# A change to a kernel

A Trainium2 kernel in Tile. Each change is traced through the code before it is run; then its result is given, and at the end why.

## The inputs

From the reference program:

~~~python
D_MODEL = 1024
BATCH = 1
SEQ = 512
DEPTH = 2
N_A_LAYERS = DEPTH // 2
N_B_LAYERS = DEPTH - N_A_LAYERS
EPS = 1e-6
GDN_HEADS = 6
GDN_DK = 128
GDN_DV = 128
GDN_QK_W = GDN_HEADS * GDN_DK
GDN_V_W = GDN_HEADS * GDN_DV
CONV_K = 4
CHUNK = 64
SWA_HEADS = 12
SWA_KV_HEADS = 2
SWA_DH = 64
SWA_GROUP = SWA_HEADS // SWA_KV_HEADS
SWA_Q_W = SWA_HEADS * SWA_DH
KV_W = SWA_KV_HEADS * SWA_DH
WINDOW = 128
SWA_BLOCK = 128
ROPE_THETA = 500000.0
ROT_DIM = SWA_DH // 4
MEM_LEN = 256
MEM_HEADS = 4
MEM_DH = 64
MEM_W = MEM_HEADS * MEM_DH
D_MIX = GDN_V_W + MEM_W
GDN_IN = 2 * GDN_QK_W + 2 * GDN_V_W + 2 * GDN_HEADS + MEM_W
SWA_IN = SWA_Q_W + MEM_W
D_FF = -(-8 * D_MODEL // (3 * 256)) * 256
kernel_name = "yoco_gdn_swa_sink_memory_trunk"
_drawn_inputs = setup_inputs
def setup_inputs(seed: int = 0) -> dict:
    key = jax.random.key(seed)
    ks = jax.random.split(key, 24)
    f32 = jnp.float32
    def dense(k, shape, fan_in):
        return jax.random.normal(k, shape, f32) * (fan_in ** -0.5)
    def gain(k, shape):
        return 1.0 + 0.02 * jax.random.normal(k, shape, f32)
    x = jax.random.normal(ks[0], (BATCH, SEQ, D_MODEL), f32)
    mem = jax.random.normal(ks[1], (BATCH, MEM_LEN, D_MODEL), f32)
    positions = (jnp.arange(SEQ, dtype=jnp.int32)[None, :]
                 + jax.random.randint(ks[2], (BATCH, 1), 0, 4096, dtype=jnp.int32))
    dt0 = jnp.exp(jax.random.uniform(ks[15], (N_A_LAYERS, GDN_HEADS), f32,
                                     math.log(1e-3), math.log(1e-1)))
    return {
        "x": x,
        "mem": mem,
        "positions": positions,
        "ln_mix": gain(ks[3], (DEPTH, D_MODEL)),
        "ln_ffn": gain(ks[4], (DEPTH, D_MODEL)),
        "ln_mem": gain(ks[5], (D_MODEL,)),
        "w_mem_kv": dense(ks[6], (DEPTH, D_MODEL, 2 * MEM_W), D_MODEL),
        "w_out": dense(ks[7], (DEPTH, D_MIX, D_MODEL), D_MIX),
        "w_gate_up": dense(ks[8], (DEPTH, D_MODEL, 2 * D_FF), D_MODEL),
        "w_down": dense(ks[9], (DEPTH, D_FF, D_MODEL), D_FF),
        "gdn_w_in": dense(ks[10], (N_A_LAYERS, D_MODEL, GDN_IN), D_MODEL),
        "gdn_conv": dense(ks[11], (N_A_LAYERS, CONV_K, 2 * GDN_QK_W + GDN_V_W), CONV_K),
        "gdn_A_log": jnp.log(jax.random.uniform(ks[12], (N_A_LAYERS, GDN_HEADS), f32, 1.0, 16.0)),
        "gdn_dt_bias": dt0 + jnp.log(-jnp.expm1(-dt0)),
        "gdn_norm": gain(ks[13], (N_A_LAYERS, GDN_DV)),
        "swa_w_q": dense(ks[14], (N_B_LAYERS, D_MODEL, SWA_IN), D_MODEL),
        "swa_sinks": 0.5 * jax.random.normal(ks[16], (N_B_LAYERS, SWA_HEADS), f32),
        "ln_kv": gain(ks[17], (D_MODEL,)),
        "w_kv": dense(ks[18], (D_MODEL, 2 * KV_W), D_MODEL),
        "ln_final": gain(ks[19], (D_MODEL,)),
    }
def setup_inputs(seed=0):
    import zlib
    import numpy as np
    out = dict(_drawn_inputs(seed))
    spreads = {}
    factors = {'ln_mix': 3.149,
     'ln_ffn': 2.978,
     'ln_mem': 8.0,
     'gdn_norm': 4.822,
     'swa_sinks': 47.444,
     'ln_kv': 8.0,
     'ln_final': 7.98}
    for name, (base, spread) in spreads.items():
        noise = np.random.default_rng([zlib.crc32(name.encode()), seed]).standard_normal(out[name].shape)
        drawn = base * np.exp(spread * noise) if base else spread * noise
        out[name] = jnp.asarray(drawn.astype(out[name].dtype))
    for name, factor in factors.items():
        out[name] = (out[name] * factor).astype(out[name].dtype)
    return out
~~~

## The kernel

This version passes the check below. Parts that the changes do not touch are left out, as marked.

~~~python
import math
from contextlib import ExitStack, contextmanager
import numpy as np
import concourse.bass as bass
import concourse.tile as tile
from concourse import mybir
F32 = mybir.dt.float32
F32R = mybir.dt.float32r
I32 = mybir.dt.int32
AF = mybir.ActivationFunctionType
ALU = mybir.AluOpType
AX = mybir.AxisListType
PSUM = bass.MemoryType.PSUM
DRAM = bass.MemoryType.DRAM
P = 128
T = 512
D = 1024
KD = D // P
H = 6
NC = 4
NH = H * NC
ML = 256
DFF = 2816
FT = DFF // P
EPS = 1e-6
NEG = -1e30
BASE = 32
NB = P // BASE
LN_EXP = "natural_log_exp_and_others"
SILU_SIN = "silu_and_others"
G_MIX, G_FFN, G_MEM, G_KV, G_FIN = (0, 8), (16, 24), 32, 40, 48
G_CONV = 56
G_GDN = G_CONV + 18 * 4
G_N = G_GDN + 1
C_ID, C_U, C_ONE, C_CAUS, C_BAND = 0, 128, 256, 384, 512
C_SEL, C_INV, C_SIGN = 768, 780, 781
C_N = 782
INV_FREQ = [float.fromhex(s) for s in (
    "0x1.0000000000000p+0", "0x1.8d275e0000000p-3", "0x1.3411900000000p-5", "0x1.ddee9c0000000p-8",
    "0x1.72ba440000000p-10", "0x1.1f91f00000000p-12", "0x1.be21880000000p-15", "0x1.5a0f4e0000000p-17")]
SHUFFLE = list(range(8, 16)) + list(range(8)) + list(range(16, 32))
def _pieces(value, bits, n):
    out = []
    for _ in range(n - 1):
        q = 2.0 ** (math.floor(math.log2(abs(value))) - bits + 1)
        p = math.floor(value / q) * q
        out.append(p)
        value -= p
    out.append(float(np.float32(value)))
    return out
def constants():
# ... lines 52 to 62 left out
    for p in range(P):
        if p % 64 < 16:
            c[p, C_INV] = INV_FREQ[p % 8]
            c[p, C_SIGN] = -1.0 if p % 64 < 8 else 1.0
    return c
class Builder:
    def __init__(self, tc, a):
        self.tc, self.nc, self.a = tc, tc.nc, a
        self.n = 0
        self.table, self.table_ins, self.table_users = None, None, []
    def t(self, pool, shape, dtype=F32, tag=None, bufs=None, name=None):
        self.n += 1
        nm = f"{name or tag}_{self.n}"
        kw = {}
        if tag is not None:
            kw["tag"] = tag
        if bufs is not None:
            kw["bufs"] = bufs
        return pool.tile(shape, dtype, name=nm, **kw)
    @contextmanager
    def banks(self, **bufs):
        with self.tc.tile_pool(name="ps", bufs=1, space=PSUM, reuse_waits="tile") as pool:
            self.pp, self.pbufs = pool, bufs
            yield
    def bank(self, tag, shape=(P, T)):
        return self.t(self.pp, list(shape), F32, tag, self.pbufs[tag])
    def nosync(self, ins, after):
        self.tc.add_manual_dep(
            ins, after.name,
            mybir.DependencyInfo(mybir.DependencyClass.NoSync, mybir.DependencyReason.DATA),
            reason="order of activations")
    def use(self, table):
        if self.table == table:
            return
        pre = self.nc.scalar.preload_act_table_set(table).ins
        if self.table_ins is not None:
            self.nosync(pre, self.table_ins)
        for u in self.table_users:
            self.nosync(pre, u)
        self.table, self.table_ins, self.table_users = table, pre, []
    def fn(self, out, in_, func, **kw):
        ins = self.nc.scalar.activation(out, in_, func, **kw).ins
        self.nosync(ins, self.table_ins)
        self.table_users.append(ins)
        return ins
    def copy(self, out, in_, **kw):
        self.copied = self.nc.scalar.activation(out, in_, AF.Copy, **kw).ins
    def square(self, out, in_):
        return self.nc.scalar.activation(out, in_, AF.Square).ins
    def mm(self, out, lhsT, rhs, start=True, stop=True):
        self.nc.tensor.matmul(out, lhsT, rhs, start=start, stop=stop)
    def tr(self, out, in_):
        k = in_.shape[0]
        self.nc.tensor.transpose(out, in_, self.ident[:k, :k])
    def tt(self, eng, out, a, b, op):
        return eng.tensor_tensor(out=out, in0=a, in1=b, op=op).ins
    def stt(self, out, in0, scalar, in1, op0, op1):
        self.nc.vector.scalar_tensor_tensor(out=out, in0=in0, scalar=scalar, in1=in1, op0=op0, op1=op1)
    def ts(self, out, in0, s1, op0, s2=None, op1=None):
        kw = {} if op1 is None else {"op1": op1}
        self.nc.vector.tensor_scalar(out=out, in0=in0, scalar1=s1, scalar2=s2, op0=op0, **kw)
    def pair(self, pool, tag=None, bufs=None):
        if tag is None:
            tag, bufs = "", KD
        return tuple(self.t(pool, [P, T], F32R, tag + p, bufs) for p in "hl")
    def split(self, src, hi, lo, eng=None):
        self.copy(hi, src)
        self.tt(eng or self.nc.vector, lo, src, hi.bitcast(F32), ALU.subtract)
    def split_gain(self, src, gain, hi, lo):
        self.copy(hi, src, scale=gain)
        self.stt(lo, src, gain, hi.bitcast(F32), ALU.mult, ALU.subtract)
    def load(self, src, pool=None, bufs=2):
        raw = self.t(pool or self.wpool, [P, D], F32, "wraw", bufs)[:, :src.shape[1]]
        self.nc.sync.dma_start(raw, src)
        return raw
    def weight(self, src, eng=None, raw=None, parts=1):
        raw = self.load(src) if raw is None else raw
        n = raw.shape[1]
        hi = self.t(self.wpool, [P, D], F32R, "whi", 3)[:, :n]
        lo = self.t(self.wpool, [P, D], F32R, "wlo", 3)[:, :n]
        for i in range(parts):
            s = slice(i * n // parts, (i + 1) * n // parts)
            self.split(raw[:, s], hi[:, s], lo[:, s], eng or self.weng)
        return hi, lo
    def mm3(self, ps, w, k, act, start, stop):
        (wh, wl), (ah, al) = w, act
        s = slice(k * P, (k + 1) * P)
        self.mm(ps, wh[:, s], ah, start, False)
        self.mm(ps, wh[:, s], al, False, False)
        self.mm(ps, wl[:, s], ah, False, stop)
    def project(self, src, acts, tag="pj", order=range(KD)):
        w = self.weight(src)
        ps = self.bank(tag)
        for n, k in enumerate(order):
            self.mm3(ps, w, k, acts[k], n == 0, n == KD - 1)
        return ps
    def rsqrt(self, out, in_, mean, eps=None):
        self.fn(out, in_, AF.Ln, scale=1.0 / mean, bias=self.eps if eps is None else eps)
        self.fn(out, out, AF.Exp, scale=-0.5)
    def rstd_of(self, tiles, pool, out, eng=None, after=None):
        acc = None
        for x in tiles:
            sq = self.t(pool, [P, x.shape[1]], F32, "sq", 4)
            ins = self.square(sq, x)
            if after is not None:
                self.nosync(ins, after)
            if acc is None:
                acc = sq
            else:
                nxt = self.t(pool, [P, x.shape[1]], F32, "sqa", 2)
                self.tt(eng or self.nc.vector, nxt, acc, sq, ALU.add)
                acc = nxt
        ps = self.bank("g")[:, :x.shape[1]]
        self.mm(ps, self.ones, acc)
        self.rsqrt(out, ps, D)
        return acc
    def build(self):
        tc, nc, a = self.tc, self.nc, self.a
        with ExitStack() as st:
            opened = lambda name, **kw: tc.tile_pool(name=name, bufs=1, reuse_waits="tile", **kw)
            pool = lambda name, **kw: st.enter_context(opened(name, **kw))
            cp = pool("const")
            self.wpool, self.apool = pool("w"), pool("acta")
            self.dpool = pool("scratch", space=DRAM)
            self.load_constants(cp)
            self.weng = nc.gpsimd
            with opened("layer0", side="right") as self.mpool:
                with self.banks(pj=3, g=2, sc=3):
                    with opened("early", side="right") as ep:
                        self.mem_and_norm(ep)
                        self.gates(ep)
                    with opened("gdn", side="right") as gp:
                        mix = self.gdn(gp)
                    self.bpool, xp = pool("actb"), pool("x")
                    self.x = [self.t(xp, [P, T], F32, f"x{k}") for k in range(KD)]
                    for k in range(KD):
                        nc.sync.dma_start(self.x[k], a["xT"][:, k, :])
                    self.rstd, self.cosT, self.sinT = (self.t(xp, [P, T], F32, n) for n in ("rstd", "cosT", "sinT"))
                    h = self.output(xp, 0, mix, self.bpool)
                with opened("ffn0", side="right") as fp, self.banks(pj=4, g=4):
                    self.ffn(fp, xp, 0, h, self.apool, rope=True)
            with self.banks(pj=2, g=2, pt=2, sc=2):
                with opened("swa", side="right") as sp:
                    mix = self.swa(sp)
                h = self.output(xp, 1, mix, self.apool)
            with opened("ffn1", side="right") as fp, self.banks(pj=4, g=4):
                self.ffn(fp, xp, 1, h, self.bpool)
                self.final(fp)
    def load_constants(self, cp):
        nc, a = self.nc, self.a
        c = self.t(cp, [P, C_N], F32, "consts")
        g = self.t(cp, [P, G_N], F32, "gains")
        s = self.t(cp, [P, 24], F32, "small")
        nc.sync.dma_start(g, a["gains"])
        self.consts, self.gains, self.small = c, g, s
        self.ident = c[:, C_ID:C_ID + P]
        self.U = c[:, C_U:C_U + P]
        self.ones = c[:, C_ONE:C_ONE + P]
        self.caus = c[:, C_CAUS:C_CAUS + P]
        self.band = c[:, C_BAND:C_BAND + 2 * P]
        self.one = c[:, C_ONE:C_ONE + 1]
        v = self.t(cp, [P, 2], F32, "eps")
        nc.vector.memset(v[:, 0:1], EPS)
        nc.vector.memset(v[:, 1:2], EPS * EPS * P)
        self.eps, self.epsq = v[:, 0:1], v[:, 1:2]
    def fetch_constants(self):
        self.nc.sync.dma_start(self.consts, self.a["consts"])
        self.nc.sync.dma_start(self.small, self.a["small"].partition_broadcast(P))
    def gain(self, base, k):
        return self.gains[:, base + k:base + k + 1]
    def mem_and_norm(self, ep):
        nc, a = self.nc, self.a
        mem = self.t(ep, [P, KD, ML], F32, "mem")
        x = self.t(ep, [P, KD, T], F32, "x")
        mh = self.t(ep, [P, KD, ML], F32R, "mh")
        ml = self.t(ep, [P, KD, ML], F32R, "ml")
        self.use(LN_EXP)
        early = lambda src: self.load(src, ep, 6)
        raw = [self.t(ep, [P, D], F32, "wraw", 6)]
        for k in range(0, KD, 2):
            nc.sync.dma_start(mem[:, k:k + 2, :], a["memT"][:, k:k + 2, :])
            if k < 4:
                s = slice(k // 2 * T, (k // 2 + 1) * T)
                nc.sync.dma_start(raw[0][:, s], a["wmk"][0, 0][:, s])
        raw += [early(s) for s in (a["wmk"][0, 1], a["wmv"][0, 0], a["wmv"][0, 1])]
        self.fetch_constants()
        for k in range(KD):
            self.split_gain(mem[:, k, :], self.gain(G_MEM, k), mh[:, k, :], ml[:, k, :])
        raw += [early(s) for s in (a["wmk"][1, 0], a["wmk"][1, 1])]
        nc.sync.dma_start(x[:, 0:2, :], a["xT"][:, 0:2, :])
        raw += [early(s) for s in (a["wmv"][1, 0], a["wmv"][1, 1])]
        for k in range(2, KD, 2):
            nc.sync.dma_start(x[:, k:k + 2, :], a["xT"][:, k:k + 2, :])
        self.kept = {}
        mr = self.t(ep, [P, ML], F32, "mr")
        mc = self.t(ep, [P, 2], F32, "mc")
        xr = self.xr = self.t(self.mpool, [P, T], F32, "xr")
        mem_stats = lambda after: self.memory_stats(ep, mem, mr, mc, after)
        def keys(layer):
            ps, ks = [], []
            for m in range(2):
                w = self.weight(None, nc.gpsimd if layer else nc.vector, raw[4 * layer + m], 1 if m + layer else 2)
                ps.append(self.bank("pj")[:, :ML])
                for k in range(KD):
                    self.mm3(ps[m], w, k, (mh[:, k, :], ml[:, k, :]), k == 0, k == KD - 1)
            if layer == 0:
                mem_stats(self.copied)
            for m in range(2):
                kt = self.t(ep, [P, ML], F32, "kt", 2)
                self.tt(nc.vector, kt, ps[m], mr, ALU.mult)
                hl = self.keep(kt, layer, "mk", m, ep)
                if layer == 0:
                    ks.append(self.stack_keys(self.mpool, *hl, f"ms{m}"))
            return ks
        def values(layer):
            vs = []
            w = [self.weight(None, (nc.vector, nc.gpsimd)[j], raw[4 * layer + 2 + j]) for j in range(2)]
            for j in range(2):
                ps = self.bank("pj")[:, :ML]
                s = slice(j * P, (j + 1) * P)
                for k in range(KD):
                    wh, wl = w[k // 4]
                    c = slice((k % 4) * ML, (k % 4 + 1) * ML)
                    self.mm(ps, mh[:, k, s], wh[:, c], k == 0, False)
                    self.mm(ps, ml[:, k, s], wh[:, c], False, False)
                    self.mm(ps, mh[:, k, s], wl[:, c], False, k == KD - 1)
                vt = self.t(ep, [P, ML], F32, "kt", 2)
                self.copy(vt, ps, scale=mc[:, j:j + 1])
                vs.append(self.keep(vt, layer, "mv", j, self.mpool))
            return vs
        def norm():
            self.h = []
            for k in range(KD):
                self.h.append(self.pair(self.apool))
                self.split_gain(x[:, k, :], self.gain(G_MIX[0], k), *self.h[k])
        self.memK = keys(0)
        self.memV = values(0)
        wab = self.t(ep, [P, KD, 12], F32, "wab")
        nc.sync.dma_start(wab, a["wab"])
        w = self.wab = self.t(ep, [P, KD, 64], F32R, "wabs")
        nc.gpsimd.memset(w.bitcast(F32), 0.0)
        self.copy(w[:, :, 0:12], wab)
        self.tt(nc.vector, w[:, :, 32:44], wab, w[:, :, 0:12].bitcast(F32), ALU.subtract)
        keys(1)
# ... lines 307 to 309 left out
    def memory_stats(self, ep, mem, mr, mc, after):
        acc = self.rstd_of([mem[:, k, :] for k in range(KD)], ep, mr, after=after)
        pc = self.bank("g")
        for j in range(2):
            self.mm(pc[:, j:j + 1], acc[:, j * P:(j + 1) * P], self.one)
        self.rsqrt(mc, pc[:, 0:2], D)
    def keep(self, src, layer, name, m, pool):
        if layer == 0:
            hl = [self.t(pool, [P, ML], F32R, f"{name}{m}{p}") for p in "hl"]
            self.split(src, *hl)
            return hl
        if m == 0:
            self.kept[name] = self.t(self.dpool, [P, 2, ML], F32, name)
        self.nc.sync.dma_start(self.kept[name][:, m, :], src)
    def fetch(self, sp, name, tag):
        src = self.t(sp, [P, 2 * ML], F32, tag, 2)
        self.nc.sync.dma_start(src, self.kept[name].rearrange("p m i -> p (m i)"))
        hl = [self.t(sp, [P, 2 * ML], F32R, name + p) for p in "hl"]
        self.split(src, *hl)
        return hl
    def gates(self, ep):
        nc, a = self.nc, self.a
        w = self.wab
        ps = self.bank("pj")[:64, :]
        for k in range(KD):
            hi, lo = self.h[k]
            self.mm(ps, w[:, k, :], hi, k == 0, False)
            self.mm(ps, w[:, k, :], lo, False, k == KD - 1)
        ab = self.t(ep, [64, T], F32, "ab")
        self.tt(nc.vector, ab, ps, self.xr[:64], ALU.mult)
        pt = self.bank("g")
        sel = self.consts[:64, C_SEL:C_SEL + 12]
        for c in range(NC):
            self.mm(pt[:, c * 12:(c + 1) * 12], ab[:, c * P:(c + 1) * P], sel)
        pv = pt[:, 0:48].rearrange("p (c e) -> p e c", e=12)
        z = self.t(ep, [P, 12, NC], F32, "z")
        self.copy(z[:, 0:H, :], pv[:, 0:H, :])
        self.tt(nc.vector, z[:, H:, :], pv[:, H:, :],
                self.small[:, 6:12].unsqueeze(2).to_broadcast([P, H, NC]), ALU.add)
        l = self.t(ep, [P, 12, NC], F32, "l")
        self.stt(l, z, -1.0, z, ALU.mult, ALU.max)
        self.fn(l, l, AF.Exp, scale=-1.0)
        self.fn(l, l, AF.Ln, bias=self.one)
        self.lnb = self.t(self.mpool, [P, H, NC], F32, "lnb")
        self.stt(self.lnb, z[:, 0:H, :], 0.0, l[:, 0:H, :], ALU.min, ALU.subtract)
        ea = self.t(ep, [P, H], F32, "ea")
        self.fn(ea, self.small[:, 0:6], AF.Exp)
        g = self.t(ep, [P, H, NC], F32, "gate")
        self.stt(g, z[:, H:, :], 0.0, l[:, H:, :], ALU.max, ALU.add)
        self.stt(g, g, -1.0, ea.unsqueeze(2).to_broadcast([P, H, NC]), ALU.mult, ALU.mult)
        g2 = g.rearrange("p h c -> p (h c)")
        pg = self.bank("g")
        self.mm(pg[:NH, 64:64 + P], g2, self.U)
        self.mm(pg[:, 0:NH], self.U, g2)
        self.mm(pg[:, NH:2 * NH], self.ones, g2)
        row = self.t(ep, [NH, P], F32, "row")
        self.copy(row, pg[:NH, 64:64 + P])
        dr = self.t(self.dpool, [1, NH * P], F32, "dr")
        nc.sync.dma_start(dr.rearrange("o (n i) -> (o n) i", i=P), row)
        self.dr = dr
        self.ngc = self.t(self.mpool, [P, NH], F32, "ngc")
# ... lines 371 to 376 left out
        self.glc = self.t(self.mpool, [P, NH], F32, "glc")
        self.tt(nc.vector, self.glc, pg[:, NH:2 * NH], self.ngc, ALU.add)
    def normed(self, m):
        ps = self.project(self.a["win"][m], self.h)
        self.tt(self.nc.vector, ps, ps, self.xr, ALU.mult)
        return ps
    def conv_tile(self, m, out):
        ps = self.normed(m)
        tap = lambda j: self.gains[:, G_CONV + 4 * m + j:G_CONV + 4 * m + j + 1]
        self.copy(out, ps, scale=tap(3))
        for j in (2, 1, 0):
            s = 3 - j
            self.stt(out[:, s:], ps[:, :T - s], tap(j), out[:, s:], ALU.mult, ALU.add)
        return out
    def gdn(self, gp):
# ... lines 392 to 399 left out
        DT = [self.t(gp, [P, NC, P], F32, f"DT{h}") for h in range(H)]
# ... lines 401 to 405 left out
        N = [every[:, h * NC:(h + 1) * NC, :] for h in range(H)]
# ... lines 407 to 477 left out
        AT = DT
# ... lines 479 to 490 left out
        S = [None] * H
# ... lines 492 to 522 left out
    def base_inverse(self, gp, base_in):
# ... lines 524 to 528 left out
        L = big(0)
        nc.sync.dma_start(L.rearrange("p a b -> p (a b)"), base_in.rearrange("n b e -> (n b) e"))
        X = big(1)
# ... lines 532 to 543 left out
        for nm, src in (("basex", X), ("basext", Xt)):
# ... lines 545 to 559 left out
    def solve(self, gp, h, N, X64, Tt):
        X = X64[:, h * NC:(h + 1) * NC, :]
        B = BASE
        part = lambda ps, a, w: ps[:, a * w * NC:(a + 1) * w * NC].rearrange("p (c m) -> p c m", c=NC)
        ps = self.bank("sc")
# ... lines 565 to 578 left out
        ps = self.bank("sc")
        B = 2 * BASE
# ... lines 581 to 589 left out
    def scan_step(self, gp, h, c, S, kn, Tt, kg, vt, qg, AT, br):
        nc = self.nc
        i = h * NC + c
        s = slice(c * P, (c + 1) * P)
        ps = self.bank("sc", [P, 4, P])
        if S is None:
            R = vt[:, c, :]
        else:
            self.mm(ps[:, 0, :], kn[:, s], S)
            R = self.t(gp, [P, P], F32, "R", 3)
            self.stt(R, ps[:, 0, :], self.negc[:, i:i + 1], vt[:, c, :], ALU.mult, ALU.add)
        self.mm(ps[:, 1, :], Tt[:, c, :], R)
        v = self.t(gp, [P, P], F32, "vn", 3)
        self.copy(v, ps[:, 1, :], scale=br[:, c:c + 1])
        new = None
        if c < NC - 1:
            self.mm(ps[:, 3, :], kg[:, c, :], v)
            new = self.t(gp, [P, P], F32, "S", 6)
            if S is None:
                self.nc.vector.tensor_copy(new, ps[:, 3, :])
            else:
                self.stt(new, S, self.egl[:, i:i + 1], ps[:, 3, :], ALU.mult, ALU.add)
        if S is not None:
            self.mm(ps[:, 2, :], S, qg[:, c, :], True, False)
        self.mm(ps[:, 2, :], v, AT[:, c, :], S is None, True)
        self.copy(qg[:, c, :], ps[:, 2, :])
        return new
    def stack_queries(self, pool, hi, lo, tags=("qs0", "qs1")):
        out = [self.t(pool, [P, T], F32R, t, 3) for t in tags]
        for b in range(2):
            r = slice(64 * b, 64 * b + 64)
            o = slice(64 - 64 * b, 128 - 64 * b)
            self.nc.sync.dma_start(out[b][r].bitcast(F32), hi[r].bitcast(F32))
            self.nc.sync.dma_start(out[b][o].bitcast(F32), lo[r].bitcast(F32))
        return out
    def stack_keys(self, pool, hi, lo, name):
        out = []
        for b in range(2):
            r = slice(64 * b, 64 * b + 64)
            two = []
            for p, src in enumerate((hi, lo)):
                n = src.shape[1]
                d = self.t(pool, [P, n], F32R, f"{name}{b}{p}")
                for o in (slice(0, 64), slice(64, 128)):
                    self.nc.sync.dma_start(d[o].bitcast(F32), src[r].bitcast(F32))
                two.append(d)
            out.append(two)
        return out
    def attention(self, pool, q, kk, vv, m, out, sinks=None):
        nc = self.nc
        win = sinks is not None
        bufs = 2 if "pt" in self.pbufs else 1
        sm = [self.t(pool, [P, 2, 2, 2 * P], F32, "sm", 2 * bufs) for _ in range(2)]
        sm = [t[:, n] for t in sm for n in range(2)]
# ... lines 644 to 646 left out
        for n0 in range(0, NC, 2):
            for b in range(2):
                ps = self.bank("g", [P, 2, 2 * P])
                for n in (n0, n0 + 1):
                    ks = slice((n - 1) * P if n else 0, (n + 1) * P) if win else slice(0, ML)
                    c0 = P if win and n == 0 else 0
                    qs = slice(n * P, (n + 1) * P)
                    o = ps[:, n - n0, c0:]
                    self.mm(o, q[b][:, qs], kk[b][0][:, ks], True, False)
                    self.mm(o, q[b][:, qs], kk[b][1][:, ks], False, True)
                i = b * NC + n0
                if win:
                    for n in (n0, n0 + 1):
                        c0 = 0 if n else P
                        nc.vector.tensor_tensor_reduce(
                            out=sm[n][:, b, c0:], in0=ps[:, n - n0, c0:], in1=self.band[:, c0:], scale=1.0,
                            scalar=NEG, op0=ALU.add, op1=ALU.max, accum_out=mx[:, b * NC + n:b * NC + n + 1])
                else:
                    nc.vector.tensor_reduce(out=mx[:, i:i + 2], in_=ps, op=ALU.max, axis=AX.X)
                    self.ts(nm[:, i:i + 2], mx[:, i:i + 2], -0.125, ALU.mult)
                    for n in (n0, n0 + 1):
                        i = b * NC + n
                        self.fn(sm[n][:, b, :], ps[:, n - n0, :], AF.Exp, scale=0.125, bias=nm[:, i:i + 1],
                                accum_out=den[:, i:i + 1])
        if win:
            sk = sinks.unsqueeze(2).to_broadcast([P, 2, NC])
            v4 = lambda ap: ap.rearrange("p (b n) -> p b n", b=2)
            self.stt(v4(mx), v4(mx), 0.125, sk, ALU.mult, ALU.max)
            self.ts(nm, mx, -1.0, ALU.mult)
            es = self.t(pool, [P, 2 * NC], F32, "es", 2)
            self.tt(nc.vector, v4(es), v4(nm), sk, ALU.add)
            self.fn(es, es, AF.Exp)
            for n in range(NC):
                c0 = 0 if n else P
                for b in range(2):
                    i = b * NC + n
                    self.fn(sm[n][:, b, c0:], sm[n][:, b, c0:], AF.Exp, scale=0.125, bias=nm[:, i:i + 1],
                            accum_out=den[:, i:i + 1])
            self.tt(nc.vector, den, den, es, ALU.add)
        nc.vector.reciprocal(den, den)
        po = []
        for n in range(NC):
            if n % 2 == 0:
                po.append(self.bank("sc"))
            c0 = P if win and n == 0 else 0
            w = 2 * P - c0
            p = sm[n][:, :, c0:]
            dn = den.rearrange("p (b n) -> p n b", b=2)[:, n, :]
            if n % 2:
                for b in range(2):
                    self.copy(p[:, b], p[:, b], scale=dn[:, b:b + 1])
            else:
                self.tt(nc.gpsimd, p, p, dn.unsqueeze(2).to_broadcast([P, 2, w]), ALU.mult)
            pt = self.bank("pt" if "pt" in self.pbufs else "g", [P, 2, 2, P])
            k0 = c0 // P
            for j in range(k0, 2):
                for b in range(2):
                    self.tr(pt[:, j, b, :], sm[n][:, b, j * P:(j + 1) * P])
            th = self.t(pool, [P, 2, 2, P], F32R, "pth", bufs)
            tl = self.t(pool, [P, 2, 2, P], F32R, "ptl", bufs)
            self.copy(th[:, k0:], pt[:, k0:])
            self.tt(nc.vector, tl[:, k0:], pt[:, k0:], th[:, k0:].bitcast(F32), ALU.subtract)
            o = po[n // 2][:, (n % 2) * 2 * P:(n % 2 + 1) * 2 * P]
            for j in range(k0, 2):
                if win:
                    vh, vl = (x[:, n - 1 + j, :] for x in vv)
                else:
                    vh, vl = (x[:, m * P:(m + 1) * P] for x in vv[j])
                fh = th[:, j].rearrange("p b q -> p (b q)")
                fl = tl[:, j].rearrange("p b q -> p (b q)")
                self.mm(o, vh, fh, j == k0, False)
                self.mm(o, vh, fl, False, False)
                self.mm(o, vl, fh, False, j == 1)
        oh, ol = out
        for half in range(2):
            for b in range(2):
                r = slice(64 * b, 64 * b + 64)
                src = po[half][r].rearrange("p (n b q) -> p n b q", n=2, b=2)[:, :, b, :]
                c = slice(half * 2 * P, (half + 1) * 2 * P)
                hi = oh[r, c].rearrange("p (n q) -> p n q", n=2)
                self.copy(hi, src)
                self.tt(nc.vector, ol[r, c].rearrange("p (n q) -> p n q", n=2), src, hi.bitcast(F32), ALU.subtract)
    def output(self, xp, layer, mix, hpool):
        nc, a = self.nc, self.a
        self.weng = nc.vector
        h = []
        self.acc = None
        for m in range(KD):
            ps = self.project(a["wout"][layer, m], mix, ("pj", "pj", "g", "g")[m % 4],
                              (6, 7, 0, 1, 2, 3, 4, 5))
            self.tt(nc.vector, self.x[m], ps, self.x[m], ALU.add)
            hl = self.pair(hpool)
            self.split_gain(self.x[m], self.gain(G_FFN[layer], m), *hl)
            h.append(hl)
            self.acc = self.accumulate(xp, self.acc, self.x[m], m)
        return h
    def ffn(self, fp, xp, layer, h, apool, rope=False):
        nc, a = self.nc, self.a
        acc = self.acc
        half = FT // 2
        for f0 in (0, half):
            acts = []
            for f in range(f0, f0 + half):
                pg = self.project(a["wgu"][layer, 2 * f], h, "pj")
                pu = self.project(a["wgu"][layer, 2 * f + 1], h, "g")
                if f == 0:
                    self.rstd_from(acc)
                    self.use(SILU_SIN)
                g = self.t(fp, [P, T], F32, "fg", 2)
                self.tt(nc.vector, g, pg, self.rstd, ALU.mult)
                self.fn(g, g, AF.Silu)
                self.tt(nc.gpsimd, g, g, self.rstd, ALU.mult)
                u = self.t(fp, [P, T], F32, "fu", 2)
                self.tt(nc.vector, u, pu, g, ALU.mult)
                hl = self.pair(apool) if f - f0 < KD else self.pair(fp, f"ac{f - f0}")
                self.split(u, *hl)
                acts.append(hl)
                if rope and f == 4:
                    self.rope_tables(fp)
            self.acc = None
            for m in range(KD):
                ps = self.bank("pj")
                for j, n in ((0, 6), (6, 5)):
                    c = (f0 + j) * P
                    w = self.weight(a["wdn"][layer, m][:, c:c + n * P])
                    for k in range(n):
                        self.mm3(ps, w, k, acts[j + k], j + k == 0, j + k == half - 1)
                self.tt(nc.vector, self.x[m], ps, self.x[m], ALU.add)
                if f0:
                    self.acc = self.accumulate(xp, self.acc, self.x[m], m)
    def rstd_from(self, acc):
        self.use(LN_EXP)
        ps = self.bank("g")
        self.mm(ps, self.ones, acc)
        self.rsqrt(self.rstd, ps, D)
    def accumulate(self, pool, acc, x, m):
        sq = self.t(pool, [P, T], F32, "sq", 2)
        self.square(sq, x)
        if acc is None:
            return sq
        nxt = self.t(pool, [P, T], F32, "sqa", 2)
        self.tt(self.nc.vector if m > 4 else self.nc.gpsimd, nxt, acc, sq, ALU.add)
        return nxt
    def rope_tables(self, pool):
        nc, a = self.nc, self.a
        pi = self.t(pool, [P, T], I32, "rpi")
        nc.sync.dma_start(pi, a["positions"].partition_broadcast(P))
        r = self.t(pool, [P, T], F32, "rr")
        n = self.t(pool, [P, T], F32, "rn")
        nc.vector.tensor_copy(r, pi)
        self.ts(r, r, self.consts[:, C_INV:C_INV + 1], ALU.mult)
        magic = 1.5 * 2.0 ** 23
        for turn in (2 * math.pi * 4096, 2 * math.pi):
            self.ts(n, r, float(np.float32(1.0 / turn)), ALU.mult, magic, ALU.add)
            self.ts(n, n, -magic, ALU.add)
            for part in _pieces(turn, 7, 5):
                self.stt(r, n, -part, r, ALU.mult, ALU.add)
        self.ts(r, r, math.pi * (1 - 1e-7), ALU.min, -math.pi * (1 - 1e-7), ALU.max)
        sn = self.t(pool, [P, T], F32, "rsn")
        self.fn(sn, r, AF.Sin)
        self.ts(self.sinT, sn, self.consts[:, C_SIGN:C_SIGN + 1], ALU.mult)
        self.ts(r, r, math.pi / 2, ALU.add)
        self.ts(n, r, math.pi, ALU.is_gt, -2 * math.pi, ALU.mult)
        self.tt(nc.vector, r, r, n, ALU.add)
        self.ts(r, r, math.pi * (1 - 1e-7), ALU.min, -math.pi * (1 - 1e-7), ALU.max)
        self.fn(self.cosT, r, AF.Sin)
    def rope(self, pool, ps, hi, lo):
        nc = self.nc
        q = self.t(pool, [P, T], F32, "rq", 2)
        s = self.t(pool, [P, T], F32, "rs", 2)
        nc.vector.stream_shuffle(s, ps, SHUFFLE)
        self.tt(nc.vector, q, ps, self.cosT, ALU.mult)
        self.tt(nc.vector, s, s, self.sinT, ALU.mult)
        self.tt(nc.vector, q, q, s, ALU.add)
        self.split(q, hi, lo)
    def swa(self, sp):
        nc, a = self.nc, self.a
        self.weng = nc.gpsimd
        part = lambda t, m: t[:, m * ML:(m + 1) * ML]
        memK = self.stack_keys(sp, *self.fetch(sp, "mk", "rq"), "ms")
        memK = [[[part(t, m) for t in two] for two in memK] for m in range(2)]
# ... lines 828 to 830 left out
        for t, base, pool in ((h, G_MIX[1], self.apool), (hk, G_KV, self.bpool)):
            for k in range(KD):
                t.append(self.pair(pool))
                self.split_gain(self.x[k], self.gain(base, k), *t[k])
        sinks = self.small[:, 12:24].rearrange("p (b t) -> p t b", b=2)
        kk, vv = [], []
        def queries(t):
            ps = self.project(a["wq"][t], h)
            if len(qs) == 0:
                self.rstd_from(self.acc)
                for table in (self.cosT, self.sinT):
                    self.tt(nc.vector, table, table, self.rstd, ALU.mult)
            q = self.pair(sp, "q", 1)
            if t < 6:
                self.rope(sp, ps, *q)
            else:
                n = self.t(sp, [P, T], F32, "rq", 2)
                self.tt(nc.vector, n, ps, self.rstd, ALU.mult)
                self.split(n, *q)
            qs[t] = self.stack_queries(sp, *q)
        def keys():
            k = self.pair(sp, "q", 1)
            self.rope(sp, self.project(a["wkv"][0], hk), *k)
            kk.extend(self.stack_keys(sp, *k, "ks"))
        def values():
            ps = self.project(a["wkv"][1], hk)
            v = self.t(sp, [P, T], F32, "rs", 2)
            self.tt(nc.vector, v, ps, self.rstd, ALU.mult)
            vv.append(v)
        def transpose_values():
            v = vv.pop()
            pt = self.bank("g")
            for c in range(NC):
                self.tr(pt[:, c * P:(c + 1) * P], v[:, c * P:(c + 1) * P])
            hl = [self.t(sp, [P, NC, P], F32R, n) for n in ("vh", "vl")]
            flat = lambda ap: ap.rearrange("p c i -> p (c i)")
            self.copy(flat(hl[0]), pt)
            self.tt(nc.vector, flat(hl[1]), pt, flat(hl[0]).bitcast(F32), ALU.subtract)
            vv.extend(hl)
        def attend(t):
            mix[t] = self.pair(self.bpool)
            if t < 6:
                self.attention(sp, qs[t], kk, vv, t, mix[t], sinks[:, t, :])
            else:
                self.attention(sp, qs[t], memK[t - 6], memV, t - 6, mix[t])
        queries(6)
        queries(7)
        keys()
        values()
        attend(6)
        transpose_values()
        queries(0)
        attend(7)
        for t in range(6):
            if t < 5:
                queries(t + 1)
            attend(t)
        return [mix[t] for t in range(KD)]
    def final(self, fp):
        nc = self.nc
        self.rstd_from(self.acc)
        for k in range(KD):
            o = self.t(fp, [P, T], F32, f"fin{k}")
            if k % 3 == 2:
                self.copy(o, self.x[k], scale=self.gain(G_FIN, k))
                self.tt(nc.gpsimd, o, o, self.rstd, ALU.mult)
            else:
                self.stt(o, self.x[k], self.gain(G_FIN, k), self.rstd, ALU.mult, ALU.mult)
            nc.sync.dma_start(self.a["out"][k * P:(k + 1) * P, :], o)
def layout(i):
    f = lambda n: np.ascontiguousarray(i[n])
    cols = lambda v: v.reshape(-1, P).T
    def tiles(w, order=None):
        k, m = w.shape
        t = w.reshape(k // P, P, m // P, P).transpose(2, 1, 0, 3).reshape(m // P, P, k)
        return np.ascontiguousarray(t if order is None else t[order])
    x, mem = f("x")[0], f("mem")[0]
    rows = lambda v: np.ascontiguousarray(v.T.reshape(KD, P, -1).transpose(1, 0, 2))
    mix, ffn = f("ln_mix"), f("ln_ffn")
    conv = f("gdn_conv")[0].reshape(4, 18, P).transpose(2, 1, 0).reshape(P, 72)
    gains = np.concatenate(
        [cols(mix[0]), cols(mix[1]), cols(ffn[0]), cols(ffn[1]), cols(f("ln_mem")), cols(f("ln_kv")),
         cols(f("ln_final")), conv, f("gdn_norm")[0][:, None]], axis=1)
    win = f("gdn_w_in")[0]
    ab = win[:, 3072:3084]
    wmkv = f("w_mem_kv")
    wq = f("swa_w_q")[0]
    heads = [j for t in range(6) for j in (t, t + 6)]
    q = wq[:, :768].reshape(D, 12, 64)[:, heads].reshape(D, 768)
    wo = f("w_out")
    o1 = np.concatenate([wo[1][:768].reshape(12, 64, D)[heads].reshape(768, D), wo[1][768:]])
    gu = f("w_gate_up")
    pair = [j for t in range(FT) for j in (t, FT + t)]
    return {
        "xT": rows(x), "memT": rows(mem), "positions": f("positions"), "gains": np.ascontiguousarray(gains),
        "small": np.concatenate([f("gdn_A_log"), f("gdn_dt_bias"), f("swa_sinks")], axis=1),
        "win": tiles(np.concatenate([win[:, :3072], win[:, 3084:]], axis=1)),
        "wab": np.ascontiguousarray(ab.reshape(KD, P, 12).transpose(1, 0, 2)),
        "wmk": np.stack([tiles(w[:, :256]) for w in wmkv]),
        "wmv": np.stack([w[:, 256:].reshape(2, 4, P, 256).transpose(0, 2, 1, 3).reshape(2, P, D) for w in wmkv]),
        "wout": np.stack([tiles(wo[0]), tiles(o1)]),
        "wgu": np.stack([tiles(w, pair) for w in gu]),
        "wdn": np.stack([tiles(w) for w in f("w_down")]),
        "wkv": tiles(f("w_kv")),
        "wq": tiles(np.concatenate([q, wq[:, 768:]], axis=1)),
        "consts": constants(),
    }
def kernel(**inputs):
    import concourse.bacc as bacc
    from concourse.bass_utils import run_bass_kernel_spmd
    arrays = layout({k: np.asarray(v) for k, v in inputs.items()})
    nc = bacc.Bacc("TRN2", target_bir_lowering=False, num_devices=1)
    aps = {n: nc.dram_tensor(f"in_{n}", v.shape, mybir.dt.from_np(v.dtype), kind="ExternalInput").ap()
           for n, v in arrays.items()}
    aps["out"] = nc.dram_tensor("out_0_dram", (D, T), F32, kind="ExternalOutput").ap()
    with tile.TileContext(nc) as tc:
        Builder(tc, aps).build()
    r = run_bass_kernel_spmd(nc, [{f"in_{n}": v for n, v in arrays.items()}], core_ids=[0])
    return np.ascontiguousarray(r.results[0]["out_0_dram"].T).reshape(1, T, D)
~~~

## The check

Each version is built for the chip and then run in the instruction-level simulator with its race detector on. The run must end, and the outputs must be finite and agree with the reference within bounds. A version can fail by a data race, a semaphore race, a deadlock, NaN or inf, wrong values, a read of memory that it has not written, or a refusal by the build. The simulator fills memory that was never written with NaN and refuses most reads of bytes that still belong to an earlier tile. Tile gives a tile its slot at its first write; tiles of one tag take their slots in the order in which the code first writes them, while other ready work may be reordered; a deadlock over slots is found when the kernel is built.

## Change 1, to the kernel above

~~~diff
--- before.py
+++ after.py
@@ -135,11 +135,11 @@
         raw = self.t(pool or self.wpool, [P, D], F32, "wraw", bufs)[:, :src.shape[1]]
         self.nc.sync.dma_start(raw, src)
         return raw
-    def weight(self, src, eng=None, raw=None, parts=1):
+    def weight(self, src, eng=None, raw=None, parts=1, pool=None):
         raw = self.load(src) if raw is None else raw
         n = raw.shape[1]
-        hi = self.t(self.wpool, [P, D], F32R, "whi", 3)[:, :n]
-        lo = self.t(self.wpool, [P, D], F32R, "wlo", 3)[:, :n]
+        hi = self.t(pool or self.wpool, [P, D], F32R, "whi", 3)[:, :n]
+        lo = self.t(pool or self.wpool, [P, D], F32R, "wlo", 3)[:, :n]
         for i in range(parts):
             s = slice(i * n // parts, (i + 1) * n // parts)
             self.split(raw[:, s], hi[:, s], lo[:, s], eng or self.weng)
@@ -207,7 +207,6 @@
                 h = self.output(xp, 1, mix, self.apool)
             with opened("ffn1", side="right") as fp, self.banks(pj=4, g=4):
                 self.ffn(fp, xp, 1, h, self.bpool)
-                self.final(fp)
     def load_constants(self, cp):
         nc, a = self.nc, self.a
         c = self.t(cp, [P, C_N], F32, "consts")
@@ -764,27 +763,41 @@
                 if rope and f == 4:
                     self.rope_tables(fp)
             self.acc = None
-            for m in range(KD):
+            tail = KD - 1 if f0 and layer else KD
+            down = lambda m, j, n, **kw: self.weight(a["wdn"][layer, m][:, (f0 + j) * P:(f0 + j + n) * P], **kw)
+            for m in range(tail):
                 ps = self.bank("pj")
                 for j, n in ((0, 6), (6, 5)):
-                    c = (f0 + j) * P
-                    w = self.weight(a["wdn"][layer, m][:, c:c + n * P])
+                    w = down(m, j, n)
                     for k in range(n):
                         self.mm3(ps, w, k, acts[j + k], j + k == 0, j + k == half - 1)
                 self.tt(nc.vector, self.x[m], ps, self.x[m], ALU.add)
                 if f0:
                     self.acc = self.accumulate(xp, self.acc, self.x[m], m)
-    def rstd_from(self, acc):
+        if tail < KD:
+            w = {m: [down(m, j, n, pool=fp if m == KD - 1 and tail < KD - 1 else None) for j, n in ((0, 6), (6, 5))] for m in range(tail, KD)}
+            for t in (slice(0, T // 2), slice(T // 2, T)):
+                acc = self.acc[:, t]
+                for m in range(tail, KD):
+                    ps = self.bank("pj")[:, :T // 2]
+                    for k in range(half):
+                        self.mm3(ps, w[m][k // 6], k % 6, [x[:, t] for x in acts[k]], k == 0, k == half - 1)
+                    x = self.x[m][:, t]
+                    self.tt(nc.vector, x, ps, x, ALU.add)
+                    self.accumulate(xp, acc, x, m, acc)
+                self.final(fp, acc, t)
+    def rstd_from(self, acc, t=slice(0, T)):
         self.use(LN_EXP)
-        ps = self.bank("g")
+        ps = self.bank("g")[:, t]
         self.mm(ps, self.ones, acc)
-        self.rsqrt(self.rstd, ps, D)
-    def accumulate(self, pool, acc, x, m):
-        sq = self.t(pool, [P, T], F32, "sq", 2)
+        self.rsqrt(self.rstd[:, t], ps, D)
+    def accumulate(self, pool, acc, x, m, out=None):
+        n = x.shape[1]
+        sq = self.t(pool, [P, T], F32, "sq", 2)[:, :n]
         self.square(sq, x)
         if acc is None:
             return sq
-        nxt = self.t(pool, [P, T], F32, "sqa", 2)
+        nxt = self.t(pool, [P, T], F32, "sqa", 2) if out is None else out
         self.tt(self.nc.vector if m > 4 else self.nc.gpsimd, nxt, acc, sq, ALU.add)
         return nxt
     def rope_tables(self, pool):
@@ -886,17 +899,21 @@
                 queries(t + 1)
             attend(t)
         return [mix[t] for t in range(KD)]
-    def final(self, fp):
+    def final(self, fp, acc, t):
         nc = self.nc
-        self.rstd_from(self.acc)
-        for k in range(KD):
-            o = self.t(fp, [P, T], F32, f"fin{k}")
-            if k % 3 == 2:
-                self.copy(o, self.x[k], scale=self.gain(G_FIN, k))
-                self.tt(nc.gpsimd, o, o, self.rstd, ALU.mult)
-            else:
-                self.stt(o, self.x[k], self.gain(G_FIN, k), self.rstd, ALU.mult, ALU.mult)
-            nc.sync.dma_start(self.a["out"][k * P:(k + 1) * P, :], o)
+        self.rstd_from(acc, t)
+        r = self.rstd[:, t]
+        rows = self.a["out"].rearrange("(k p) t -> p k t", p=P)
+        for k0 in range(0, KD, 2):
+            o = self.t(fp, [P, 2, T // 2], F32, f"fin{k0}", 2)
+            for k in (k0, k0 + 1):
+                x, y = self.x[k][:, t], o[:, k - k0, :]
+                if k0 == 4:
+                    self.copy(y, x, scale=self.gain(G_FIN, k))
+                    self.tt(nc.gpsimd, y, y, r, ALU.mult)
+                else:
+                    self.stt(y, x, self.gain(G_FIN, k), r, ALU.mult, ALU.mult)
+            nc.sync.dma_start(rows[:, k0:k0 + 2, t], o)
 def layout(i):
     f = lambda n: np.ascontiguousarray(i[n])
     cols = lambda v: v.reshape(-1, P).T
~~~

### Trace

1. Hunks in the diff's order.
- `weight` gains `pool=None`; `whi`/`wlo` come from `pool or self.wpool`, 3 slots each.
- `build` drops `self.final(fp)` after the layer-1 `ffn`.
- `ffn` sets `tail`, defines `down`, shortens the loop over m, and adds a block that computes the remaining m in two 256-column halves, each ending in `self.final(fp, acc, t)`. It touches `pj` banks, `sq`, `sqa`, `self.x[7]`.
- `rstd_from` takes a column slice `t` of a `g` bank and of `self.rstd`.
- `accumulate` takes `out` and narrows `sq` to the width of x.
- `final` takes `acc, t`, writes `[P, 2, T // 2]` tiles under tags fin0, fin2, fin4, fin6 with 2 slots each, and stores two row blocks per DMA.

2. Which calls reach the new block? `tail = KD - 1 if f0 and layer else KD`, and f0 takes 0 and 11. Layer 0: 8 and 8. Layer 1, f0=0: `f0 and layer` is 0, so 8. Layer 1, f0=11: 7. The block therefore runs once, with m=7 only. For layer 0, m=7 still runs in the ordinary loop and `self.acc` is the full sum that `queries` passes to `rstd_from`. The output is stored by exactly one ffn call, inside the `with` that holds `fp` and the banks, so removing the call in `build` loses nothing.

3. Does `down` name the same columns as before? Old: `c = (f0 + j) * P`, `c:c + n * P`. New: `(f0 + j) * P:(f0 + j + n) * P`. For f0=11, j=0, n=6: 1408 to 2176; j=6, n=5: 2176 to 2816, which is DFF. The lambda reads f0 when called, inside the same trip. Both agree.

4. Which pool for m=7? `pool=fp if m == KD - 1 and tail < KD - 1 else None`: 7 < 7 is false, so None, hence `wpool`. No `whi` tag opens in `fp`, and no space is added there.

5. Can the two held weights deadlock on slots? `w[7]` holds two `whi` and two `wlo`, of 3 slots. Their slots come free when the matmuls of m=5 or m=6 finish, and those were traced earlier and need nothing from m=7. `wraw` has 2 slots, each freed after its own split. No further weight is requested after these two. Both halves read held tiles, so the third slot is never needed. No cycle.

6. Does the half-width accumulation cover all terms? k runs 0..10 with `w[m][k // 6], k % 6`. k=0: weight 0, piece 0. k=5: weight 0, piece 5. k=6: weight 1, piece 0. k=10: weight 1, piece 4, the last of 5. Start is at k==0; stop at k==half-1=10. `mm3` unpacks `(ah, al) = act` from a two-element list. The moving operands are F32R slices of 256 columns; the keys already use ML=256 columns of F32R. The output is `self.bank("pj")[:, :256]`, 1024 bytes within one 2 KiB bank.

7. Could one half's start disturb the other's sum? The Trainium skill's PSUM page says `first_mm` clears the bits of the whole bank over the written quadrants. Each half asks for its own `pj` tile, and live tiles occupy separate banks (pj=4, g=4, eight in all). The second half opens no group in the first half's live bank. Closed by `ps = self.bank("pj")[:, :T // 2]` inside the loop over t.

8. Is the residual updated in the right columns? t=0: `x = self.x[7][:, 0:256]` with ps columns 0..255, from `acts[k]` columns 0..255. t=1: columns 256..511 of x, with ps 0..255 from activation columns 256..511. Shapes are [128, 256] throughout. The list's own `x` is a comprehension variable and does not leak.

9. What is `self.acc` on entry, and is the in-place add sound? `self.acc = None`, then m=0 returns the `sq` AP, and m=1..6 return new `sqa` tiles. After m=6 `self.acc` is a full [128, 512] `sqa` tile, every column written. For the half, `self.accumulate(xp, acc, x, m, acc)` writes `sq[:, :256]`, then `nxt = out`, and the vector (7 > 4) adds acc and sq into acc at identical addresses and step, which is not a shifted overlap. Half 1 uses acc columns 256..511, unaffected by half 0. The returned value is discarded, but the caller's `acc` names the written bytes. No later `sqa` tile is first written, so this slot is not reclaimed.

10. Are `sq` bytes unwritten anywhere they are read? The square writes `[:, :n]` and the add reads the same AP. For full-width x, n=512. The two halves use the two `sq` slots; earlier owners were consumed by their adds.

11. Does `rstd_from` read written PSUM? `ps = self.bank("g")[:, t]`: the matmul writes columns 0..255 or 256..511 of its bank, and Ln reads the same slice into `self.rstd[:, t]`; Exp follows in place. With the default slice, `queries` and f==0 get all 512 columns. The old rstd is last read by `fg` products of f=21, traced before; tracked dependencies hold the overwrite. In half 1, columns 256..511 of rstd are written while half 0's final reads 0..255.

12. Is the table right? The first final calls `use(LN_EXP)` from SILU_SIN: the preload follows every Silu through `nosync`. The second finds LN_EXP and returns. Between the halves only Square and Copy run, outside `fn`. The edges all point to earlier instructions, so no cycle arises.

13. Are final's tiles complete and legal? For k0=0, `o[:, 0, :]` and `o[:, 1, :]` are written by `stt`; for k0=4, k=4 and 5 go through copy and a gpsimd multiply, both SBUF, so GpSimd touches no PSUM. x[0..6] are finished; x[7] is finished in columns t, the only ones read. All operands start at partition 0, so no quadrant mismatch.

14. Does the store land correctly? `rearrange("(k p) t -> p k t", p=P)` gives row k*128+p. `rows[:, k0:k0+2, t]` is [128, 2, 256], matching o. Four pairs times two halves cover 1024 by 512 once, in 1024-byte runs; the SBUF side keeps its partitions in dim 0, as the DMA page requires. Four tags times 2 slots times 2048 bytes is 16384, equal to the old eight times 2048.

15. Weighing: no fault was found. Omitted lines lie outside the changed functions, and none of the printed callers uses an old signature. The riskiest new access is the in-place half of `self.acc` feeding the ones matmul; it is closed by `acc` being both `out` and the argument of `self.final(fp, acc, t)`. The forecast is that the run finishes with the same values as before.

Verdict before the run: it passes the check (chance of passing: 95 in 100).

### Result

The version passed the check.

## Why change 1 passed

A near version deadlocked:

~~~text
DeadlockException: Deadlock detected!
Tile sqa_1836_9841 (needed by I-9842, InstTensorTensor from kernel.py::118) is waiting for a slot of tag 'sqa' of pool 'x' (bufs=2); all of that tag's slots are held by sqa_1818_9739, sqa_1833_9802.
Tile sq_1846_9940 (needed by I-9941, InstActivation from kernel.py::111) is waiting for a slot of tag 'sq' of pool 'x' (bufs=2); all of that tag's slots are held by sq_1835_9839, sq_1843_9901.
If the tiles on a line above must be live at the same time, raise bufs= for their tag or give some of them another tag.
  line 963, in kernel: with tile.TileContext(nc) as tc:
~~~

From that version to this one:

~~~diff
--- before.py
+++ after.py
@@ -764,5 +764,5 @@
                     self.rope_tables(fp)
             self.acc = None
-            tail = KD - 2 if f0 and layer else KD
+            tail = KD - 1 if f0 and layer else KD
             down = lambda m, j, n, **kw: self.weight(a["wdn"][layer, m][:, (f0 + j) * P:(f0 + j + n) * P], **kw)
             for m in range(tail):
@@ -785,5 +785,5 @@
                     x = self.x[m][:, t]
                     self.tt(nc.vector, x, ps, x, ALU.add)
-                    acc = self.accumulate(xp, acc, x, m)
+                    self.accumulate(xp, acc, x, m, acc)
                 self.final(fp, acc, t)
     def rstd_from(self, acc, t=slice(0, T)):
@@ -792,5 +792,5 @@
         self.mm(ps, self.ones, acc)
         self.rsqrt(self.rstd[:, t], ps, D)
-    def accumulate(self, pool, acc, x, m):
+    def accumulate(self, pool, acc, x, m, out=None):
         n = x.shape[1]
         sq = self.t(pool, [P, T], F32, "sq", 2)[:, :n]
@@ -798,5 +798,5 @@
         if acc is None:
             return sq
-        nxt = self.t(pool, [P, T], F32, "sqa", 2)[:, :n]
+        nxt = self.t(pool, [P, T], F32, "sqa", 2) if out is None else out
         self.tt(self.nc.vector if m > 4 else self.nc.gpsimd, nxt, acc, sq, ALU.add)
         return nxt
~~~

The change could most easily have broken at the two `sqa` slots. `self.acc` must stay live until the second half has read its columns, so one slot is held across the whole first half.

In the near version, `KD - 2` left m=6 and m=7 to each half, and `acc = self.accumulate(xp, acc, x, m)` took a new `sqa` tile each time. In the first half, m=6 fills the second slot. The sum for m=7 reads that tile while asking for a third slot. That fits the first blocked line: `sqa_1836` waits while `sqa_1818` (by the count of tiles in the code, the sum after m=5) and `sqa_1833` (by the same count, the first half's m=6 sum) hold both slots. The `sq` line follows from it: the add that would release `sq_1835` is the blocked one itself, and the add that would release `sq_1843` writes the next `sqa` tile, so it waits behind that one.

The passing version adds in place, `self.accumulate(xp, acc, x, m, acc)`, so the block asks for no `sqa` at all. `KD - 1` also leaves one addition per half. By count, either edit alone would free the `sqa` chain (each alone: not run).

The deciding rule, from the code and the message: a tag with `bufs` 2 cannot hold a live sum, an intermediate and its successor together.

On a chip. No chip run of this version is shown, and a pass in the simulator leaves that open.

The trace in hindsight. Step 9 decided it: `acc` is both input and output of the add, and "No later `sqa` tile is first written". Recounted, m=1..6 give six `sqa` tiles and the split block none.

The counts in steps 2, 3, 6 and 14 hold: `tail` 8, 8, 8, 7; columns 1408, 2176, 2816; eleven pieces; 16384 bytes in both layouts. Step 5's slot count also holds.

No step rests on left-out lines. The pass settles, for the checker, the doubts about slots, the half-width banks, the in-place add and the paired store.

To carry over. When a running sum is split into column parts that share one starting tile, count the starting tile, the intermediate and the new result against the tag's `bufs`, or check that each part adds in place into its own columns.
